# Input stage of a two-layer mLSTM and differential-attention trunk: rotation of the scaled-input staging buffers and placement of the square scratch

A Trainium2 kernel in raw Bass, reviewed for correctness before it was run.

## The reference

~~~python
import math
import jax, jax.numpy as jnp
from jax import lax
import numpy as np
D_MODEL = 1024
BATCH = 1
SEQ = 1024
DEPTH = 2
N_MIXERS = 3
EPS = 1e-6
D_FF = 4 * D_MODEL
MLSTM_HEADS = 4
MLSTM_DV = D_MODEL // MLSTM_HEADS
MLSTM_DQK = MLSTM_DV // 2
MLSTM_CHUNK = 128
GATE_SOFTCAP = 15.0
MLSTM_QK = MLSTM_HEADS * MLSTM_DQK
MLSTM_IN = 2 * MLSTM_QK + 2 * D_MODEL + 2 * MLSTM_HEADS
DIFF_HEADS = 8
DIFF_DH = D_MODEL // (2 * DIFF_HEADS)
DIFF_DV = 2 * DIFF_DH
Q_BLOCK = 128
ROPE_THETA = 10000.0
SSD_INNER = 2 * D_MODEL
SSD_HEADDIM = 64
SSD_HEADS = SSD_INNER // SSD_HEADDIM
SSD_GROUPS = 8
SSD_STATE = 128
SSD_CONV = 4
SSD_CHUNK = 128
SSD_BC = SSD_GROUPS * SSD_STATE
SSD_CONV_DIM = SSD_INNER + 2 * SSD_BC
SSD_IN = SSD_INNER + SSD_CONV_DIM + SSD_HEADS
kernel_name = 'hybrid_mlstm_diffattn_ssd_trunk'
def rmsnorm(x, g):
    xf = x.astype(jnp.float32)
    y = xf * lax.rsqrt(jnp.mean(xf * xf, axis=-1, keepdims=True) + EPS)
    return (y * g.astype(jnp.float32)).astype(x.dtype)
def softcap(x, cap):
    return cap * jnp.tanh(x / cap)
def rope_tables(seq, dim):
    inv = ROPE_THETA ** (-jnp.arange(0, dim, 2, dtype=jnp.float32) / dim)
    ang = jnp.arange(seq, dtype=jnp.float32)[:, None] * inv[None, :]
    return jnp.cos(ang), jnp.sin(ang)
def apply_rope(x, cos, sin):
    half = x.shape[-1] // 2
    shp = (cos.shape[0],) + (1,) * (x.ndim - 3) + (half,)
    c = cos.reshape(shp).astype(x.dtype)
    s = sin.reshape(shp).astype(x.dtype)
    x1, x2 = x[..., :half], x[..., half:]
    return jnp.concatenate([x1 * c - x2 * s, x2 * c + x1 * s], axis=-1)
def sq_relu_mlp(u, w_up, w_down):
    return jnp.square(jax.nn.relu(u @ w_up)) @ w_down
def mlstm_chunkwise(q, k, v, log_i, log_f):
    bsz, seq, nh, dqk = q.shape
    dv = v.shape[-1]
    L = MLSTM_CHUNK
    nc = seq // L
    def to_chunks(t):
        t = t.reshape((bsz, nc, L, nh) + t.shape[3:])
        return jnp.moveaxis(t, 3, 2)
    q, k, v = to_chunks(q), to_chunks(k), to_chunks(v)
    li, lf = to_chunks(log_i), to_chunks(log_f)
    b = jnp.cumsum(lf, axis=-1)
    b_last = b[..., -1]
    causal = jnp.tril(jnp.ones((L, L), dtype=bool))
    d_log = jnp.where(causal, b[..., :, None] - b[..., None, :] + li[..., None, :], -jnp.inf)
    w_log = b_last[..., None] - b + li
    m_loc = jnp.max(w_log, axis=-1)
    w = jnp.exp(w_log - m_loc[..., None])
    c_loc = jnp.einsum('bchs,bchsk,bchsv->bchkv', w, k, v)
    n_loc = jnp.einsum('bchs,bchsk->bchk', w, k)
    def step(carry, inp):
        c_st, n_st, m_st = carry
        bl, ml, cl, nl = inp
        m_new = jnp.maximum(bl + m_st, ml)
        a_old = jnp.exp(bl + m_st - m_new)
        a_loc = jnp.exp(ml - m_new)
        c_new = a_old[..., None, None] * c_st + a_loc[..., None, None] * cl
        n_new = a_old[..., None] * n_st + a_loc[..., None] * nl
        return (c_new, n_new, m_new), (c_st, n_st, m_st)
    init = (jnp.zeros((bsz, nh, dqk, dv), jnp.float32),
            jnp.zeros((bsz, nh, dqk), jnp.float32),
            jnp.zeros((bsz, nh), jnp.float32))
    xs = (jnp.moveaxis(b_last, 1, 0), jnp.moveaxis(m_loc, 1, 0),
          jnp.moveaxis(c_loc, 1, 0), jnp.moveaxis(n_loc, 1, 0))
    _, (c_in, n_in, m_in) = lax.scan(step, init, xs)
    c_in = jnp.moveaxis(c_in, 0, 1)
    n_in = jnp.moveaxis(n_in, 0, 1)
    m_in = jnp.moveaxis(m_in, 0, 1)
    a_inter = b + m_in[..., None]
    m_t = jnp.maximum(a_inter, jnp.max(d_log, axis=-1))
    p = jnp.exp(d_log - m_t[..., None]) * jnp.einsum('bchld,bchsd->bchls', q, k)
    scale = jnp.exp(a_inter - m_t)
    num = jnp.einsum('bchls,bchsv->bchlv', p, v) + scale[..., None] * jnp.einsum('bchld,bchdv->bchlv', q, c_in)
    den = jnp.sum(p, axis=-1) + scale * jnp.einsum('bchld,bchd->bchl', q, n_in)
    h = num / jnp.maximum(jnp.abs(den), jnp.exp(-m_t))[..., None]
    return jnp.moveaxis(h, 2, 3).reshape(bsz, seq, nh, dv)
def mlstm_mixer(u, w_in, b_gate, norm_g, w_out):
    bsz, seq, _ = u.shape
    nh = MLSTM_HEADS
    f32 = jnp.float32
    splits = [MLSTM_QK, 2 * MLSTM_QK, 2 * MLSTM_QK + D_MODEL,
              2 * MLSTM_QK + 2 * D_MODEL, 2 * MLSTM_QK + 2 * D_MODEL + nh]
    q, k, v, o, ig, fg = jnp.split(u @ w_in, splits, axis=-1)
    bg = b_gate.astype(f32)
    log_i = softcap(ig.astype(f32) + bg[:nh], GATE_SOFTCAP)
    log_f = jax.nn.log_sigmoid(softcap(fg.astype(f32) + bg[nh:], GATE_SOFTCAP))
    hs = mlstm_chunkwise(
        q.reshape(bsz, seq, nh, MLSTM_DQK).astype(f32) * (MLSTM_DQK ** -0.5),
        k.reshape(bsz, seq, nh, MLSTM_DQK).astype(f32),
        v.reshape(bsz, seq, nh, MLSTM_DV).astype(f32),
        log_i, log_f)
    hs = rmsnorm(hs, norm_g.reshape(nh, MLSTM_DV)).reshape(bsz, seq, D_MODEL)
    out = (jax.nn.sigmoid(o.astype(f32)) * hs).astype(u.dtype)
    return out @ w_out
def diff_attention_mixer(u, w_in, lam, norm_g, w_out, layer_idx):
    bsz, seq, _ = u.shape
    nb = seq // Q_BLOCK
    q, k, v = jnp.split(u @ w_in, 3, axis=-1)
    cos, sin = rope_tables(seq, DIFF_DH)
    q = apply_rope(q.reshape(bsz, seq, DIFF_HEADS, 2, DIFF_DH), cos, sin)
    k = apply_rope(k.reshape(bsz, seq, DIFF_HEADS, 2, DIFF_DH), cos, sin)
    v = v.reshape(bsz, seq, DIFF_HEADS, DIFF_DV).transpose(0, 2, 1, 3)
    k = k.transpose(0, 2, 3, 1, 4)
    q_blocks = q.reshape(bsz, nb, Q_BLOCK, DIFF_HEADS, 2, DIFF_DH).transpose(1, 0, 3, 4, 2, 5)
    lam_init = 0.8 - 0.6 * math.exp(-0.3 * layer_idx)
    lf = lam.astype(jnp.float32)
    lam_val = jnp.exp(jnp.sum(lf[0] * lf[1])) - jnp.exp(jnp.sum(lf[2] * lf[3])) + lam_init
    key_pos = jnp.arange(seq)
    scale = DIFF_DH ** -0.5
    def block(args):
        qb, start = args
        s = jnp.einsum('bhcqd,bhckd->bhcqk', qb, k).astype(jnp.float32) * scale
        mask = key_pos[None, :] <= (start + jnp.arange(Q_BLOCK))[:, None]
        p = jax.nn.softmax(jnp.where(mask, s, -jnp.inf), axis=-1)
        a = p[:, :, 0] - lam_val * p[:, :, 1]
        return jnp.einsum('bhqk,bhkv->bhqv', a.astype(v.dtype), v)
    o = lax.map(block, (q_blocks, jnp.arange(nb) * Q_BLOCK))
    o = o.transpose(1, 0, 3, 2, 4).reshape(bsz, seq, DIFF_HEADS, DIFF_DV)
    o = rmsnorm(o, norm_g) * (1.0 - lam_init)
    return o.reshape(bsz, seq, D_MODEL) @ w_out
def causal_depthwise_conv(x, w, b):
    ch = x.shape[-1]
    y = lax.conv_general_dilated(
        x, w.reshape(SSD_CONV, 1, ch).astype(x.dtype), window_strides=(1,),
        padding=[(SSD_CONV - 1, 0)], dimension_numbers=('NWC', 'WIO', 'NWC'),
        feature_group_count=ch)
    return y + b.astype(x.dtype)
def ssd_chunked(x, dt, A, Bm, Cm):
    bsz, seq, nh, hp = x.shape
    ng, ns = Bm.shape[2], Bm.shape[3]
    r = nh // ng
    L = SSD_CHUNK
    nc = seq // L
    x = x.reshape(bsz, nc, L, ng, r, hp)
    dt = dt.reshape(bsz, nc, L, ng, r)
    Bm = Bm.reshape(bsz, nc, L, ng, ns)
    Cm = Cm.reshape(bsz, nc, L, ng, ns)
    cum = jnp.cumsum(dt * A.reshape(ng, r), axis=2)
    cum_t = jnp.moveaxis(cum, 2, -1)
    causal = jnp.tril(jnp.ones((L, L), dtype=bool))
    decay = jnp.exp(jnp.where(causal, cum_t[..., :, None] - cum_t[..., None, :], -jnp.inf))
    xdt = x * dt[..., None]
    cb = jnp.einsum('bclgn,bcsgn->bcgls', Cm, Bm)
    y_diag = jnp.einsum('bcgls,bcgrls,bcsgrp->bclgrp', cb, decay, xdt)
    decay_to_end = jnp.exp(cum[:, :, -1:] - cum)
    states = jnp.einsum('bclgn,bclgr,bclgrp->bcgrpn', Bm, decay_to_end, xdt)
    chunk_decay = jnp.exp(cum[:, :, -1])
    def step(s, inp):
        st, dec = inp
        return dec[..., None, None] * s + st, s
    init = jnp.zeros((bsz, ng, r, hp, ns), jnp.float32)
    _, s_in = lax.scan(step, init, (jnp.moveaxis(states, 1, 0), jnp.moveaxis(chunk_decay, 1, 0)))
    s_in = jnp.moveaxis(s_in, 0, 1)
    y_off = jnp.einsum('bclgn,bcgrpn,bclgr->bclgrp', Cm, s_in, jnp.exp(cum))
    return (y_diag + y_off).reshape(bsz, seq, nh, hp)
def ssd_mixer(u, w_in, conv_w, conv_b, dt_bias, A_log, D_skip, norm_g, w_out):
    bsz, seq, _ = u.shape
    f32 = jnp.float32
    z, xbc, dt = jnp.split(u @ w_in, [SSD_INNER, SSD_INNER + SSD_CONV_DIM], axis=-1)
    xbc = jax.nn.silu(causal_depthwise_conv(xbc, conv_w, conv_b))
    xs, Bm, Cm = jnp.split(xbc, [SSD_INNER, SSD_INNER + SSD_BC], axis=-1)
    xs = xs.reshape(bsz, seq, SSD_HEADS, SSD_HEADDIM).astype(f32)
    Bm = Bm.reshape(bsz, seq, SSD_GROUPS, SSD_STATE).astype(f32)
    Cm = Cm.reshape(bsz, seq, SSD_GROUPS, SSD_STATE).astype(f32)
    dt = jax.nn.softplus(dt.astype(f32) + dt_bias.astype(f32))
    A = -jnp.exp(A_log.astype(f32))
    y = ssd_chunked(xs, dt, A, Bm, Cm) + D_skip.astype(f32)[:, None] * xs
    y = y.reshape(bsz, seq, SSD_INNER).astype(u.dtype) * jax.nn.silu(z)
    y = rmsnorm(y.reshape(bsz, seq, SSD_GROUPS, SSD_INNER // SSD_GROUPS),
                norm_g.reshape(SSD_GROUPS, SSD_INNER // SSD_GROUPS)).reshape(bsz, seq, SSD_INNER)
    return y @ w_out
def setup_inputs(seed: int = 0) -> dict:
    key = jax.random.key(seed)
    ks = list(jax.random.split(key, 24))
    f32 = jnp.float32
    n_a, n_b, n_c = (len(range(m, DEPTH, N_MIXERS)) for m in range(N_MIXERS))
    res_scale = (2 * DEPTH) ** -0.5
    def dense(k, shape, fan_in, scale=1.0):
        return jax.random.normal(k, shape, f32) * (scale * fan_in ** -0.5)
    def gain(k, shape):
        return 1.0 + 0.02 * jax.random.normal(k, shape, f32)
    x = jax.random.normal(ks[0], (BATCH, SEQ, D_MODEL), f32)
    ln_mix = gain(ks[1], (DEPTH, D_MODEL))
    ln_mlp = gain(ks[2], (DEPTH, D_MODEL))
    w_up = dense(ks[3], (DEPTH, D_MODEL, D_FF), D_MODEL)
    w_down = dense(ks[4], (DEPTH, D_FF, D_MODEL), D_FF, res_scale)
    ln_f = gain(ks[5], (D_MODEL,))
    mlstm_w_in = dense(ks[6], (n_a, D_MODEL, MLSTM_IN), D_MODEL)
    mlstm_b_gate = jnp.concatenate([
        0.1 * jax.random.normal(ks[7], (n_a, MLSTM_HEADS), f32),
        jax.random.uniform(ks[8], (n_a, MLSTM_HEADS), f32, 3.0, 6.0)], axis=-1)
    mlstm_norm = gain(ks[9], (n_a, D_MODEL))
    mlstm_w_out = dense(ks[10], (n_a, D_MODEL, D_MODEL), D_MODEL, res_scale)
    diff_w_in = dense(ks[11], (n_b, D_MODEL, 3 * D_MODEL), D_MODEL)
    diff_lam = 0.1 * jax.random.normal(ks[12], (n_b, 4, DIFF_DH), f32)
    diff_norm = gain(ks[13], (n_b, DIFF_DV))
    diff_w_out = dense(ks[14], (n_b, D_MODEL, D_MODEL), D_MODEL, res_scale)
    ssd_w_in = dense(ks[15], (n_c, D_MODEL, SSD_IN), D_MODEL)
    ssd_conv_w = dense(ks[16], (n_c, SSD_CONV, SSD_CONV_DIM), SSD_CONV)
    ssd_conv_b = 0.02 * jax.random.normal(ks[17], (n_c, SSD_CONV_DIM), f32)
    dt0 = jnp.exp(jax.random.uniform(ks[18], (n_c, SSD_HEADS), f32, math.log(1e-3), math.log(1e-1)))
    ssd_dt_bias = dt0 + jnp.log(-jnp.expm1(-dt0))
    ssd_A_log = jnp.log(jax.random.uniform(ks[19], (n_c, SSD_HEADS), f32, 1.0, 16.0))
    ssd_D = 1.0 + 0.1 * jax.random.normal(ks[20], (n_c, SSD_HEADS), f32)
    ssd_norm = gain(ks[21], (n_c, SSD_INNER))
    ssd_w_out = dense(ks[22], (n_c, SSD_INNER, D_MODEL), SSD_INNER, res_scale)
    return {'x': x, 'ln_mix': ln_mix, 'ln_mlp': ln_mlp, 'w_up': w_up, 'w_down': w_down, 'ln_f': ln_f,
            'mlstm_w_in': mlstm_w_in, 'mlstm_b_gate': mlstm_b_gate, 'mlstm_norm': mlstm_norm,
            'mlstm_w_out': mlstm_w_out, 'diff_w_in': diff_w_in, 'diff_lam': diff_lam,
            'diff_norm': diff_norm, 'diff_w_out': diff_w_out, 'ssd_w_in': ssd_w_in,
            'ssd_conv_w': ssd_conv_w, 'ssd_conv_b': ssd_conv_b, 'ssd_dt_bias': ssd_dt_bias,
            'ssd_A_log': ssd_A_log, 'ssd_D': ssd_D, 'ssd_norm': ssd_norm, 'ssd_w_out': ssd_w_out}
def reference(x, ln_mix, ln_mlp, w_up, w_down, ln_f,
              mlstm_w_in, mlstm_b_gate, mlstm_norm, mlstm_w_out,
              diff_w_in, diff_lam, diff_norm, diff_w_out,
              ssd_w_in, ssd_conv_w, ssd_conv_b, ssd_dt_bias, ssd_A_log, ssd_D, ssd_norm, ssd_w_out):
    h = x
    for i in range(DEPTH):
        kind, j = i % N_MIXERS, i // N_MIXERS
        u = rmsnorm(h, ln_mix[i])
        if kind == 0:
            mix = mlstm_mixer(u, mlstm_w_in[j], mlstm_b_gate[j], mlstm_norm[j], mlstm_w_out[j])
        elif kind == 1:
            mix = diff_attention_mixer(u, diff_w_in[j], diff_lam[j], diff_norm[j], diff_w_out[j], i)
        else:
            mix = ssd_mixer(u, ssd_w_in[j], ssd_conv_w[j], ssd_conv_b[j], ssd_dt_bias[j],
                            ssd_A_log[j], ssd_D[j], ssd_norm[j], ssd_w_out[j])
        h = h + mix
        h = h + sq_relu_mlp(rmsnorm(h, ln_mlp[i]), w_up[i], w_down[i])
    return rmsnorm(h, ln_f)
_drawn_inputs = setup_inputs
def setup_inputs(seed=0):
    import zlib
    import numpy as np
    out = dict(_drawn_inputs(seed))
    spreads = {}
    factors = {'ln_mix': 4.089,
     'ln_mlp': 3.487,
     'ln_f': 2.709,
     'mlstm_norm': 8.0,
     'diff_lam': 3.256,
     'diff_norm': 8.0}
    for name, (base, spread) in spreads.items():
        noise = np.random.default_rng([zlib.crc32(name.encode()), seed]).standard_normal(out[name].shape)
        drawn = base * np.exp(spread * noise) if base else spread * noise
        out[name] = __import__('jax').numpy.asarray(drawn.astype(out[name].dtype))
    for name, factor in factors.items():
        out[name] = (out[name] * factor).astype(out[name].dtype)
    return out
~~~

## The kernel before

This version failed with a data race:

~~~text
RaceCondition: Single-core race (core 0)
WRITE(sq) without proper synchronization with prior op READ(sq) which is DVE instruction #7, but this WRITE is only synchronized with DVE instructions through #4.
Prior Instruction I-12954 : DVE TensorTensor wait:S[emit_hi]>=2 out=[dt.float32r@one_lo0_set:[[4096, 128], [512, 4], [1, 128]]] in=[dt.float32@sq_set:[[1024, 128], [1, 512]], dt.float32@one_hi0_set:[[4096, 128], [512, 4], [1, 128]]] op=AluOpType.subtract  update:S[act_ready]++1
Current Instruction I-12957 : DVE TensorTensor wait:S[xt_done]>=3 out=[dt.float32@sq_set:[[1024, 128], [1, 1024]]] in=[dt.float32@aps_set:[[2048, 128], [1, 1024]], dt.float32@gains_set:[[49, 128], [1, 8], [0, 128]]] op=AluOpType.mult  update:S[x_scaled]++1
~~~

Parts that the change does not touch are left out, as marked.

~~~python
import math
import concourse.bass as bass
from concourse import mybir
from contextlib import ExitStack
import numpy as np
D = 1024
S = 1024
P = 128
NT = D // P
HALF = S // 2
NB = S // P
DFF = 4 * D
MH = 4
MV = D // MH
MQ = MV // 2
AH = 8
EPS = 1e-6
CAP = 15.0
NEG = -1e30
BATCHES = [-(-(m + 1) // 3) for m in range(NB)]
BEFORE = [sum(BATCHES[:m]) for m in range(NB)]
BATCH = sum(BATCHES)
RSQRT_LINKS = 9
FEED_AT = [(2, 0, 0), (2, 3, 2), (2, 2, 2), (1, 2, 2), (1, 2, 2), (0, 2, 1), (1, 2, 1), (1, 2, 1),
           (1, 3, 4)]
FEED = 3 * 16
FEED_LAST_AT = [(3, 0, 0), (2, 2, 2), (1, 2, 1), (1, 1, 1), (1, 1, 0), (0, 1, 0), (1, 1, 0), (1, 1, 0),
                (1, 3, 3)]
FEED_LAST = 2 * 16
assert sum(map(sum, FEED_AT[:NB])) < 40
SWAP_AT = [1, 3]
MAP = [slice(0, 64), slice(64, 128)]
LAM_INIT = 0.8 - 0.6 * math.exp(-0.3 * 1)
# ... lines 34 to 58 left out
def trunk(nc, x, ln_mix, ln_mlp, w_up, w_down, ln_f, m_w_in, m_b, m_norm, m_w_out,
          a_w_in, a_lam, a_norm, a_w_out, cos_t, sin_t, out):
    f32, f32r, i32 = mybir.dt.float32, mybir.dt.float32r, mybir.dt.int32
    ALU, ACT, AX = mybir.AluOpType, mybir.ActivationFunctionType, mybir.AxisListType
    ds = bass.ds
    G_GATE = 0
    G_MIX = [1, 1 + 24 + 8]
    G_OUT = [g + 24 for g in G_MIX]
    LATE = [MV // P, 1]
    EARLY = [NT - n for n in LATE]
    EARLY_AT = [[3, 4, 5, 6, 7, 8], [3, 4, 5, 6, 7, 8, 8]]
    HID_OUT = [0, 2 * LATE[0]]
    def tokens(role):
        return 2 - role
    UNITS = 8
    STAGES = 7
    UP_A = ["a11", "a12u", "s", "s", "a21", "s", "a22u"]
    DOWN_A = ["a11", "s", "s", "a21", "s", "a22d", "a12d"]
    ADDS = 8
# ... lines 78 to 87 left out
    UP_ADDS = DOWN_ADDS = {"s1": 0, "s3": 2, "s2": 4, "s4": 6}
    def added_at(layer, unit, which, q):
        return ADDS * (UNITS * layer + unit) + UP_ADDS[which] + q + 1
    B_FIRST = 2 * NT // 2
    B_UNIT = 2 * STAGES
    B_LAYER = B_FIRST + 2 * 5 + 4 * B_UNIT
# ... lines 94 to 100 left out
    T_LAYER = 8 * 5
# ... lines 102 to 107 left out
    ORDER = [(role, j, t) for role in (2, 1) for j in (1, 0) for t in range(4)]
    H_FIRST = [0, 4]
# ... lines 110 to 116 left out
    B_LOADS = {}
# ... lines 118 to 121 left out
    B_SAVES = {}
# ... lines 123 to 125 left out
    hspill = nc.dram_tensor("hspill", [P, NT, S], f32, kind="Internal").ap()
    xs = nc.dram_tensor("xs", [STAGES, P, 2, 4, HALF], f32, kind="Internal").ap()
    with ExitStack() as ctx:
        def sem(name):
            return ctx.enter_context(nc.semaphore(name))
        def sb(name, shape, dt=f32, stack=ctx):
            return stack.enter_context(nc.sbuf_tensor(name, shape, dt))
        h = sb("h", [P, NT, S])
        rstd_bc = sb("rstd_bc", [P, 2, HALF])
        acc = sb("acc", [P, 2, HALF])
        with ExitStack() as s:
            a12d = sb("a12d", [P, 4, HALF], stack=s)
        relu = sb("relu", [P, 2, HALF])
        sq = sb("sq", [P, 2, HALF])
        ident = sb("ident", [P, P])
        ones = sb("ones", [P, P])
# ... lines 142 to 171 left out
        with ExitStack() as s:
            x_tok = sb("x_tok", [P, NB, D], stack=s)
        with ExitStack() as s:
            m_next = sb("m_next", [P, 4, S], stack=s)
            m_cur = sb("m_cur", [P, 4, S], stack=s)
            mo = sb("mo", [P, 2, S], stack=s)
            nm = sb("nm", [P, 2, HALF], stack=s)
            vt = sb("vt", [P, 2, MV + 1], stack=s)
# ... lines 180 to 182 left out
        with ExitStack() as s:
            a_next = sb("a_next", [P, 3, S], stack=s)
            swap = sb("swap", [P, 2, S], stack=s)
            q_hi = sb("q_hi", [P, 2, S], f32r, stack=s)
            q_lo = sb("q_lo", [P, 2, S], f32r, stack=s)
            k_st = sb("k_st", [P, 2, S], f32r, stack=s)
            cosb = sb("cosb", [P, S], stack=s)
            sinb = sb("sinb", [P, S], stack=s)
            ee = sb("ee", [P, 2, S], stack=s)
            at = sb("at", [P, NB, P], stack=s)
        b_ring = [sb(f"b_ring{j}", [P, 2, 4, HALF], f32r) for j in range(3)]
        a11 = sb("a11", [P, 4, HALF])
        a0_hi = sb("a0_hi", [P, NT, P], f32r)
        a0_lo = sb("a0_lo", [P, NT, P], f32r)
        A_HI = [a0_hi, w_hi[:, 1], w_hi[:, 0]]
        A_LO = [a0_lo, w_lo[:, 1], w_lo[:, 0]]
        RAW = {"a11": a11, "a12u": a12u, "a12d": a12d, "a21": a21, "a22u": a22u, "a22d": a22d, "s": s_blk}
        HID = {(1, 1): h11, (1, 2): h12, (2, 1): h21, (2, 2): h22}
        def half_of(block, q):
            return block[:, :, 2 * q * P:(2 * q + 2) * P]
        def tiles_of(block, q):
            return block[:, 2 * q:2 * q + 2]
        def kt_view(t):
            return t.rearrange("p (k n) c -> p k (n c)", n=2)
        def h_block(i, role, q):
            half = tokens(role)
            t = 4 * (i - 1) + 2 * q
            return h[:, t:t + 2, half * HALF:(half + 1) * HALF]
        def flat(t):
            return t.rearrange("p a b -> p (a b)")
        sc, rowsel, rows = sq, relu, flat(acc[:, :, :])
        mv_cur, mk_cur, mq_cur = m_cur[:, 0:2], m_cur[:, 2], m_cur[:, 3]
        kw, em, pm, qs = (cb[:, 2 * j:2 * j + 2] for j in range(4))
        selrow = flat(cb[:, :, :])
        hnf = flat(hn[:, :, :])
        g_z = flat(rowsel[:, :, :])
        g_ti, g_tf, g_ex = (flat(sc[q:q + MH]) for q in (0, 32, 64))
        g_nlf, g_afloor, g_akey, g_astate = (flat(nm[q:q + MH]) for q in (0, 32, 64, 96))
        g_li, g_nb = hnf[0:MH, 0:S], hnf[0:MH, S:2 * S]
        g_m = m_cur[0:MH, 0]
        g_out = m_cur[:, 1]
        gain = gains[:, 0:5 * NT].rearrange("p (e t) -> p e t", t=NT)
        ROW = [0, 2, 1, 3, 4]
        mgain = gains[:, 5 * NT:6 * NT]
        gain_rows = relu[0:6 * NT + 1, 1, 0:P]
        vtok = relu[:, :, :].rearrange("p a b -> p (a b)").rearrange("p (n d) -> p n d", d=P)
        o8 = sq[:, :, :].rearrange("p a b -> p (a b)").rearrange("p (n d) -> p n d", d=P)
        dps = ctx.enter_context(nc.psum_tensor("dps", [P, 2, HALF], f32))
        aps = ctx.enter_context(nc.psum_tensor("aps", [P, 4, HALF], f32))
        mps = ctx.enter_context(nc.psum_tensor("mps", [P, 2, HALF], f32))
        def x_pair(n):
            b = 2 * (n % 2)
            return aps[:, b:b + 2].rearrange("p a (k c) -> p (a k) c", c=P)
        def x_scaled_at(n):
            return (sq if n % 2 == 0 else acc)[:, :, :].rearrange("p a (k c) -> p (a k) c", c=P)
        def token_piece(t, n, j):
            return t[j][:, n // 4, :, (n % 4) * P:(n % 4 + 1) * P]
        def x_bank(q):
            return aps[:, 2 * q:2 * q + 2]
        def z_bank(q):
            return (dps if q == 0 else mps)[:, 0:2]
        def out_bank(n, j):
            return [aps[:, j], aps[:, 2 + j], dps[:, j]][n % 3]
        gain_ld, const_ld, cs_ld = sem("gain_ld"), sem("const_ld"), sem("cs_ld")
        gain_done, gain_ready = sem("gain_done"), sem("gain_ready")
        gate_split, z_ready = sem("gate_split"), sem("z_ready")
        gate_ld = sem("gate_ld")
        x_ld = [sem(f"x_ld{d}") for d in range(NT)]
        w_ld = [sem("w_ld0"), sem("w_ld1")]
        w_split = sem("w_split")
        const_ok = sem("const_ok")
        half_done = sem("half_done")
        evac = sem("evac")
        act_ready = sem("act_ready")
        emit_hi = sem("emit_hi")
        hid_ready = sem("hid_ready")
        raw_ld = {n: sem(f"{n}_ld") for n in ("a11", "a12u", "a12d", "a21", "a22u", "a22d")}
        a_added, a_hi, a_ready = sem("a_added"), sem("a_hi"), sem("a_ready")
        b_hi, b_ready = sem("b_hi"), sem("b_ready")
        b_ld = [sem(f"b_ld{j}") for j in range(3)]
        b_saved = [sem(f"b_saved{j}") for j in range(3)]
        x12_ready, t_ready = sem("x12_ready"), sem("t_ready")
        hs_done = sem("hs_done")
        p1_read, p2_read, p5_read, u2_read = sem("p1_read"), sem("p2_read"), sem("p5_read"), sem("u2_read")
        u3_read, p3_read, p4_read = sem("u3_read"), sem("p3_read"), sem("p4_read")
        relu_ready, h_ready = sem("relu_ready"), sem("h_ready")
        bc_read = sem("bc_read")
        y_early_hi, y_early = sem("y_early_hi"), sem("y_early")
        ysplit = sem("ysplit")
        xt_done, x_scaled, x_squared = sem("xt_done"), sem("x_scaled"), sem("x_squared")
        h_first, h_rest = sem("h_first"), sem("h_rest")
        ss_done = sem("ss_done")
        rstd_ready, bc_done = sem("rstd_ready"), sem("bc_done")
        spilled = sem("spilled")
        reloaded = [sem("early_reloaded"), sem("late_reloaded")]
        dve_chain, act_chain, pool_chain = sem("dve_chain"), sem("act_chain"), sem("pool_chain")
        lam_sums, lam_exp = sem("lam_sums"), sem("lam_exp")
        gate_act, gate_dve = sem("gate_act"), sem("gate_dve")
        gt_done, gates_ready = sem("gt_done"), sem("gates_ready")
        rowsel_ready, rb_done, nm_ready = sem("rowsel_ready"), sem("rb_done"), sem("nm_ready")
        sig_ready = sem("sig_ready")
        a_done, v_ready, e_ready, p_ready = sem("a_done"), sem("v_ready"), sem("e_ready"), sem("p_ready")
        n_done, st_ready, num_out = sem("n_done"), sem("st_ready"), sem("num_out")
        hy_ready = sem("hy_ready")
        hy_done, y_out = sem("hy_done"), sem("y_out")
        swapped = [sem("q_swapped"), sem("k_swapped")]
        pool_rot, rot_ready, qk_hi, qk_ready = sem("pool_rot"), sem("rot_ready"), sem("qk_hi"), sem("qk_ready")
        q_lo_ready, q_repeated = sem("q_lo_ready"), sem("q_repeated")
        vt_done, vt_ready = sem("vt_done"), sem("vt_ready")
# ... lines 292 to 300 left out
        def _(sp):
# ... lines 302 to 308 left out
            def load_x(start, end):
                for n in range(start, end):
                    sp.dma_start(x_tok[:, n], x_v[:, n]).then_inc(x_ld[n], 16)
            load_x(0, 1)
            for row, src in ((0, ln_mix), (2 * NT, ln_mlp), (4 * NT, ln_f), (5 * NT, m_norm), (6 * NT, a_norm)):
# ... lines 314 to 324 left out
            def mixer_loads(layer):
                def six(i, first=False):
                    g = G_MIX[layer] + 6 * i
                    for p in range(6):
# ... lines 329 to 346 left out
                        if first and p == 1:
# ... lines 348 to 350 left out
                            else:
                                sp.wait_ge(act_ready, 48)
                            sp.dma_start(hspill, h[:, :, :]).then_inc(spilled, 16)
                six(0, True)
# ... lines 355 to 390 left out
            def mlp_loads(layer):
# ... lines 392 to 403 left out
                save_b(layer, 2)
                sp.wait_ge(act_ready, 16 * (2 * layer + 2))
                load_a("a12d", down_block(layer, 0, 1, 2))
                a11_free(layer, 0)
# ... lines 408 to 571 left out
        def _(pe):
# ... lines 573 to 601 left out
            def sum_half(half, to=mps):
                for j in range(4 * half, 4 * half + 4):
                    last = nc.tensor.matmul(to[:, 0, j:j + 1], acc[:, half, (j % 4) * P:(j % 4 + 1) * P],
                                            ones[:, 0:1], start=True, stop=True)
                return last
            def sum_squares(e, to=mps):
                pe.wait_ge(act_ready, 16 * (e + 1))
                sum_half(0, to)
                sum_half(1, to).then_inc(ss_done, 1)
# ... lines 611 to 617 left out
            def first_panel(g, e):
                half_panel(g, g % 2, 0, *one, act_ready, 16 * e)
                sum_squares(e)
                half_panel(g, g % 2, 1, *one, act_ready, 16 * e,
                           hook=lambda: broadcast_rstd(e))
            def panels(g, slot0, n, hi, lo, ready=None, base=0, skip=0):
# ... lines 624 to 627 left out
            UP_OUT = ["x", "z", "z", "x", "x", "z", "x"]
            DOWN_OUT = ["x", "z", "x", "x", "z", "x", "z"]
            UP_NEW = [True, True, True, False, False, False, False]
            DOWN_NEW = [True, True, False, False, False, False, True]
# ... lines 632 to 727 left out
            def x_transposes(n):
# ... lines 729 to 732 left out
                for d in range(NT):
                    last = nc.tensor.transpose(x_pair(n)[:, d], x_tok[:, n, d * P:(d + 1) * P], ident[:, :])
                last.then_inc(xt_done, 1)
            def gate_half(half, hook=None):
                pe.wait_ge(act_ready, 8 * (half + 1))
                for d in range(NT):
                    rh, rl = (piece(v, d, half) for v in one)
# ... lines 740 to 907 left out
            pe.wait_ge(p2_read, read_at(1, UNITS - 1, 1))
            pe.wait_ge(act_ready, 16 * 4 + 8)
            sum_half(0)
            for n in range(2):
                out_block(n)
            pe.wait_ge(act_ready, 16 * 5)
            sum_half(1).then_inc(ss_done, 1)
            for n in range(2, NB):
                out_block(n)
        @block.scalar
        def _(act):
# ... lines 919 to 922 left out
            def emit(e, d, half, n, ready, value):
                cut = slice(half * HALF, (half + 1) * HALF)
                act.wait_ge(ready, value)
                act.wait_ge(act_ready, n - 1)
                src = h[:, d, cut]
                last = nc.scalar.activation(sq[:, half], src, ACT.Square)
                if half == tokens(1):
                    last = nc.scalar.activation(b_ring[d // 4][:, 0, d % 4], src, ACT.Copy,
# ... lines 931 to 1018 left out
            def square(layer, c, block, q):
# ... lines 1020 to 1023 left out
                t = tiles_of([h11, h22, h12, h21][block], q)
                nc.scalar.activation(t, t, ACT.Square).then_inc(h_ready, 1)
            def last_emit(layer, n):
                e = 2 * layer + 2 if layer == 0 else 4
# ... lines 1028 to 1034 left out
                else:
                    act.wait_ge(act_ready, 16 * e + n - 1)
                nc.scalar.activation(a11[:, n % 2], h[:, d, cut], ACT.Square)
                if e == 4:
                    to = h[:, d, cut]
# ... lines 1040 to 1071 left out
                            b_split(layer, unit + 1, 0, 0)
                            b_split(layer, unit + 1, 0, 1)
                        elif (s, q) == (6, 1):
                            b_split(layer, unit + 1, 1, 0)
                        if ps == 1:
                            square(layer, c, 0, pq)
                        elif ps == 4:
                            square(layer, c, 1, pq)
                        elif ps == 5:
                            square(layer, c, 2, pq)
                        elif ps == 6:
                            square(layer, c, 3, pq)
            def down(layer, c):
                unit = 2 * c + 1
                for s in range(STAGES):
                    for q in range(2):
                        a_split(layer, unit, 2 * s + q + 2)
                        if (s, q) == (0, 0):
                            square(layer, c, 3, 1)
                            b_split(layer, unit, 1, 1)
                        elif (s, q) == (0, 1):
                            b_split(layer, unit, 2, 0)
                        elif (s, q) == (1, 0):
                            b_split(layer, unit, 2, 1)
                        elif (s, q) == (1, 1):
                            b_split(layer, unit, 3, 0)
                        elif (s, q) == (2, 0):
                            b_split(layer, unit, 3, 1)
                            b_split(layer, unit, 4, 0)
                        elif (s, q) == (2, 1):
                            b_split(layer, unit, 4, 1)
                        elif (s, q) == (3, 1):
                            b_split(layer, unit, 5, 0)
                        elif (s, q) == (4, 0):
                            b_split(layer, unit, 5, 1)
                        elif (s, q) == (4, 1):
                            b_split(layer, unit, 6, 0)
                        elif (s, q) == (5, 0):
                            b_split(layer, unit, 6, 1)
                        if c == 3:
                            last_emits(layer, s, q)
            def last_emits(layer, s, q):
                at = {(4, 0): (0, 2), (4, 1): (2, 4), (5, 0): (4, 6), (5, 1): (6, 8), (6, 0): (8, 10),
                      (6, 1): (10, 16)}.get((s, q), (0, 0))
                for n in range(*at):
                    last_emit(layer, n)
            def mlp(layer):
                for c in range(4):
                    up(layer, c)
                    down(layer, c)
            for n in range(NB):
                act.wait_ge(x_ld[n], 16)
                if n >= 2:
                    act.wait_ge(x_squared, n - 1)
                nc.scalar.activation(mo[:, n % 2], x_tok[:, n], ACT.Square,
                                     accum_out=small[:, 3, n:n + 1]).then_inc(x_squared, 1)
                act.wait_ge(x_scaled, n + 1)
                if n not in H_FIRST:
                    nc.scalar.activation(h[:, :, n * P:(n + 1) * P], x_pair(n), ACT.Copy).then_inc(h_rest, 1)
                for j in range(2):
                    nc.scalar.activation(token_piece(one[0], n, j), x_scaled_at(n)[:, 4 * j:4 * j + 4],
                                         ACT.Copy).then_inc(emit_hi, 1)
            act.wait_ge(z_ready, 3)
            ch.link(nc.scalar.activation(g_ti, g_z[0:MH], ACT.Tanh, scale=1.0 / CAP, bias=gbias[0:MH, 1:2]))
            ch.link(nc.scalar.activation(g_tf, g_z[32:32 + MH], ACT.Tanh, scale=1.0 / CAP,
                                         bias=gbias[32:32 + MH, 1:2]))
            ch.link(nc.scalar.activation(g_ex, g_tf, ACT.Exp, scale=-CAP))
            nc.scalar.activation(g_nlf, g_ex, ACT.Ln, bias=1.0)
            nc.scalar.activation(g_li, g_ti, ACT.Copy, scale=CAP).then_inc(gate_act, 1)
            act.wait_ge(lam_sums, 1)
            nc.scalar.activation(lamc[:, 0:2], lamc[:, 2:4], ACT.Exp).then_inc(lam_exp, 1)
            act.wait_ge(gate_dve, 1)
            nc.scalar.activation(g_out[32:32 + MH], g_afloor, ACT.Exp)
            nc.scalar.activation(g_out[64:64 + MH], g_akey, ACT.Exp)
            nc.scalar.activation(rows[32:32 + MH], g_astate, ACT.Exp, scale=-1.0)
            nc.scalar.activation(rows[0:MH], g_m, ACT.Copy, scale=-1.0).then_inc(gate_act, 1)
            act.wait_ge(gates_ready, 1)
            def mlstm_core(hd):
                g = G_MIX[0] + 6 * hd
                act.wait_ge(evac, 2 * (g + 6))
                nc.scalar.activation(mo[:, :, :], mo[:, :, :], ACT.Sigmoid).then_inc(sig_ready, 1)
                act.wait_ge(nm_ready, hd + 1)
                for s in range(NB + 1):
                    if s < NB:
                        c, n, b = s, 8 * hd + s, s % 2
                        act.wait_ge(a_done, n + 1)
                        if c >= 2:
                            act.wait_ge(n_done, n - 1)
                        nc.scalar.activation(kw[:, b], aps[:, b, 0:P], ACT.Copy, scale=cols[:, 2, c, ds(hd, 1)])
                        nc.scalar.activation(vt[:, b, 0:MV], aps[:, b, P:3 * P], ACT.Copy).then_inc(v_ready, 1)
                        if c >= 2:
                            act.wait_ge(p_ready, n - 1)
                        nc.scalar.activation(em[:, b], nm[:, c // 4, (c % 4) * P:(c % 4 + 1) * P], ACT.Exp,
                                             bias=cols[:, 0, c, ds(hd, 1)]).then_inc(e_ready, 1)
                    if s >= 1:
                        c, n, b = s - 1, 8 * hd + s - 1, (s - 1) % 2
                        act.wait_ge(n_done, n + 1)
                        nc.scalar.activation(hn[:, c], aps[:, 2 + b, 0:MV + 1], ACT.Copy)
                        nc.scalar.activation(mps[:, 1, b * MV:(b + 1) * MV], aps[:, 2 + b, 0:MV], ACT.Square,
                                             accum_out=small[:, 3, c:c + 1]).then_inc(num_out, 1)
            with act.Fori(0, MH) as hd:
                mlstm_core(hd)
            split_y(0)
            emissions(1, G_OUT[0])
            mlp(0)
            act.wait_ge(hs_done, half_stage(0, UNITS - 1, 6, 1))
            act.wait_ge(act_ready, 16 * 3)
            act.dma_start(cosb[:, :], cos_t).then_inc(cs_ld, 16)
            act.dma_start(sinb[:, :], sin_t).then_inc(cs_ld, 16)
# ... lines 1181 to 1199 left out
            def exponentials(hd, m):
                n, w = 8 * hd + m, P * (m + 1)
                for c in range(2):
                    act.wait_ge(max_ready, 2 * n + c + 1)
                    if m >= 1 and c == 0:
                        act.wait_ge(t_done, BATCH * hd + BEFORE[m])
                    nc.scalar.activation(ee[:, c, 0:w], flat(aps[:, 2 * c:2 * c + 2])[:, 0:w],
                                         ACT.Exp, bias=small[:, 7 + c, m:m + 1],
                                         accum_out=small[:, 9 + c, m:m + 1]).then_inc(exp_done, 1)
# ... lines 1209 to 1215 left out
            def attention_core(hd, more):
                for s in range(1, NB + 1):
# ... lines 1218 to 1236 left out
                    nc.scalar.activation(o8[:, m], mps[:, 0, 3 * P:4 * P], ACT.Copy,
                                         scale=small[:, 11, m:m + 1])
                    nc.scalar.activation(acc[:, b, 0:P], mps[:, 0, 3 * P:4 * P], ACT.Square,
                                         scale=small[:, 11, m:m + 1],
                                         accum_out=small[:, 3, m:m + 1]).then_inc(o_out, 1)
# ... lines 1242 to 1263 left out
        def _(dve):
            ch = Chain(dve, dve_chain)
            def emit(e, d, half, n):
                cut = slice(half * HALF, (half + 1) * HALF)
                dve.wait_ge(emit_hi, n + 1)
                nc.vector.tensor_tensor(acc[:, half], acc[:, half], sq[:, half], ALU.add).then_inc(act_ready, 1)
                if half == tokens(1):
                    ring = b_ring[d // 4]
# ... lines 1272 to 1284 left out
            def norm(e, sums=mps):
# ... lines 1286 to 1292 left out
                if e in (0, 2):
                    dve.wait_ge(bc_done, e + 1)
                    nc.vector.tensor_copy(rstd_bc[:, 0], aps[:, 0])
                    ch.link(nc.vector.tensor_copy(rstd_bc[:, 1], aps[:, 1]))
            def take(g, half, dst, scale=1.0):
                dve.wait_ge(half_done, 2 * g + half + 1)
                nc.vector.scalar_tensor_tensor(dst, dps[:, half], scale, rstd_bc[:, half], ALU.mult,
                                               ALU.mult).then_inc(evac, 1)
            def add_h(g, d, half):
# ... lines 1302 to 1316 left out
            def out_product(layer):
                nc.vector.memset(acc[:, :, :], 0.0)
                for d in range(NT):
                    late = d >= EARLY[layer]
# ... lines 1321 to 1386 left out
            def up_add(layer, unit, s, q):
# ... lines 1388 to 1401 left out
                else:
                    half = tokens(1)
                    nc.vector.scalar_tensor_tensor(tiles_of(h21, q), x_bank(q), 0.0,
                                                   rstd_bc[:, half:half + 1].broadcast_to([P, 2, HALF]),
                                                   ALU.max, ALU.mult).then_inc(p4_read, 1)
            def up_relu(layer, unit, s, q):
# ... lines 1408 to 1414 left out
                else:
                    dve.wait_ge(p3_read, n)
                    t, half = tiles_of(h12, q), tokens(2)
                nc.vector.scalar_tensor_tensor(t, t, 0.0, rstd_bc[:, half:half + 1].broadcast_to([P, 2, HALF]),
                                               ALU.max, ALU.mult).then_inc(relu_ready, 1)
            def down_add(layer, unit, s, q):
# ... lines 1421 to 1429 left out
            def mlp_rstd(layer):
                dve.wait_ge(bc_done, 2 * layer + 2)
                ch.link(nc.vector.tensor_copy(rstd_bc[:, :, :], mps[:, 0:2]))
                nc.vector.memset(acc[:, :, :], 0.0).then_inc(bc_read, 1)
            def up(layer, c):
                unit = 2 * c
# ... lines 1436 to 1508 left out
                        elif (s, q) == (2, 1):
                            b_rest(layer, unit, 4, 1)
                        elif (s, q) == (3, 0):
                            later_t(layer, unit, 3, 0)
                        elif (s, q) == (3, 1):
                            later_t(layer, unit, 3, 1)
                            b_rest(layer, unit, 5, 0)
                        elif (s, q) == (4, 0):
                            b_rest(layer, unit, 5, 1)
                        elif (s, q) == (4, 1):
                            b_rest(layer, unit, 6, 0)
                        elif (s, q) == (5, 0):
                            b_rest(layer, unit, 6, 1)
                        if c == 3:
                            last_emits(layer, s, q)
                if c == 3:
                    down_add(layer, unit, 6, 1)
                    for n in range(14, 16):
                        last_emit(layer, n)
            def last_emit(layer, n):
                e = 2 if layer == 0 else 4
                role, j, t = ORDER[n]
                d, half = 4 * j + t, tokens(role)
                cut = slice(half * HALF, (half + 1) * HALF)
                dve.wait_ge(emit_hi, 16 * e + n + 1)
                if n > 0:
                    dve.wait_ge(act_ready, 16 * e + n)
                add = nc.vector.tensor_tensor(acc[:, half], acc[:, half], a11[:, n % 2], ALU.add)
                if e == 4:
                    add.then_inc(act_ready, 1)
                else:
                    nc.vector.scalar_tensor_tensor(piece(one[1], d, half), h[:, d, cut], gain[:, ROW[e], d:d + 1],
                                                   piece(one[0], d, half).bitcast(f32), ALU.mult,
                                                   ALU.subtract).then_inc(act_ready, 1)
            def last_emits(layer, s, q):
                at = {(4, 0): (0, 2), (4, 1): (2, 4), (5, 0): (4, 6), (5, 1): (6, 8), (6, 0): (8, 10),
                      (6, 1): (10, 14)}.get((s, q), (0, 0))
                for n in range(*at):
                    last_emit(layer, n)
            def mlp(layer):
                for c in range(4):
                    up(layer, c)
                    down(layer, c)
            def x_rest(n):
                dve.wait_ge(emit_hi, 2 * n + 2)
                for j in range(2):
                    nc.vector.tensor_tensor(token_piece(one[1], n, j), x_scaled_at(n)[:, 4 * j:4 * j + 4],
                                            token_piece(one[0], n, j).bitcast(f32),
                                            ALU.subtract).then_inc(act_ready, 1)
            dve.wait_ge(gain_done, 1)
            nc.vector.tensor_copy(gains[:, :], mps[:, 1, 0:6 * NT + 1]).then_inc(gain_ready, 1)
            dve.wait_ge(gain_ready, 1)
            for n in range(NB):
                dve.wait_ge(xt_done, n + 1)
                nc.vector.tensor_tensor(x_scaled_at(n), x_pair(n),
                                        gain[:, ROW[0]].unsqueeze(2).broadcast_to([P, NT, P]),
                                        ALU.mult).then_inc(x_scaled, 1)
                if n in H_FIRST:
                    nc.vector.tensor_copy(h[:, :, n * P:(n + 1) * P], x_pair(n)).then_inc(h_first, 1)
                if n == 0:
                    dve.wait_ge(gate_ld, 32)
                    ch.link(nc.vector.tensor_copy(w_hi[:, 0], w_raw[:, 0]))
                    nc.vector.tensor_tensor(w_lo[:, 0], w_raw[:, 0], w_hi[:, 0].bitcast(f32),
                                            ALU.subtract).then_inc(gate_split, 1)
                if n >= 1:
                    x_rest(n - 1)
            x_rest(NB - 1)
            def gate_take(half):
                dve.wait_ge(half_done, 2 * half + 1)
                nc.vector.tensor_copy(g_z[0:32 + MH, half * HALF:(half + 1) * HALF],
                                      dps[0:32 + MH, half]).then_inc(evac, 1)
            gate_take(0)
            norm(0)
            gate_take(1)
            dve.wait_ge(evac, 2)
            def mlstm_takes(hd, start, end):
                dsts = [(m_next[:, 0], 1.0), (m_next[:, 1], 1.0), (m_next[:, 2], 1.0),
                        (m_next[:, 3], MQ ** -0.5), (mo[:, 0], 1.0), (mo[:, 1], 1.0)]
                for u in range(start, end):
                    if u % 8 == 7:
                        (dst, scale), half = dsts[u // 16], (u // 8) % 2
                        take(G_MIX[0] + 6 * hd + u // 16, half, dst[:, half * HALF:(half + 1) * HALF], scale)
            for half in range(2):
                z = g_z[0:32 + MH, half * HALF:(half + 1) * HALF]
                nc.vector.tensor_tensor(z, z, rstd_bc[0:32 + MH, half], ALU.mult).then_inc(z_ready, 1)
            dve.wait_ge(const_ld, 16 * 3)
            nc.vector.tensor_scalar(gbias[0:4, 1:2], gbias[0:4, 0:1], 1.0 / CAP, None, ALU.mult)
            nc.vector.tensor_scalar(gbias[32:36, 1:2], gbias[32:36, 0:1], 1.0 / CAP, None,
                                    ALU.mult).then_inc(z_ready, 1)
            pairs = selrow[:, 0:P]
            ch.link(nc.vector.tensor_tensor(pairs[:, 0:64], lam[:, 0], lam[:, 1], ALU.mult))
            ch.link(nc.vector.tensor_tensor(pairs[:, 64:128], lam[:, 2], lam[:, 3], ALU.mult))
            nc.vector.tensor_reduce(lamc[:, 2:4], pairs.rearrange("p (a b) -> p a b", a=2),
                                    AX.X, ALU.add).then_inc(lam_sums, 1)
            nc.vector.tensor_scalar(again[:, 0:1], gains[:, 6 * NT:6 * NT + 1], 1.0 - LAM_INIT, None, ALU.mult)
            nc.vector.memset(g_out, 0.0)
            nc.vector.memset(rows, 0.0)
            nc.vector.memset(vt[:, :, MV:MV + 1], 1.0)
            nc.vector.memset(mst[:, 0:1], 0.0)
            mlstm_takes(0, 0, 16)
            dve.wait_ge(gate_act, 1)
            chunk = [slice(c * P, (c + 1) * P) for c in range(NB)]
            for c in range(NB):
                last = nc.vector.tensor_tensor_scan(out=g_nb[:, chunk[c]], data0=g_nlf[:, chunk[c]],
                                                    data1=g_nlf[:, chunk[c]], initial=0.0,
                                                    op0=ALU.add, op1=ALU.max)
            ch.link(last)
            g_g = g_out[0:MH]
            ch.link(nc.vector.tensor_tensor(g_g, g_li, g_nb, ALU.add))
# ... lines 1618 to 1638 left out
            def mlstm_core(hd, feed):
                dve.wait_ge(evac, 2 * (G_MIX[0] + 6 * hd + 4))
                nc.vector.tensor_scalar(flat(rowsel[:, :, :]), rows, ident[:, ds(hd, 1)], None,
                                        ALU.mult).then_inc(rowsel_ready, 1)
                nc.vector.tensor_scalar(selrow, rows, ident[:, ds(hd + 32, 1)], None,
# ... lines 1644 to 1695 left out
                for half in range(2):
                    for j in range(2):
                        cut = slice(half * HALF, (half + 1) * HALF)
                        nc.vector.scalar_tensor_tensor(h[:, ds(2 * hd + j, 1), cut].rearrange("p a b -> p (a b)"),
                                                       aps[:, 2 * j + half], mgain[:, ds(2 * hd + j, 1)],
                                                       mo[:, j, cut], ALU.mult, ALU.mult).then_inc(y_out, 1)
                dve.wait_ge(y_out, 4 * hd + 4)
            PER_HEAD = 9 + RSQRT_LINKS
# ... lines 1704 to 1739 left out
            def mask_and_max(hd, m):
                n, w = 8 * hd + m, P * (m + 1)
                for c in range(2):
                    dve.wait_ge(s_done, 2 * n + c + 1)
                    diag = aps[:, 2 * c + m // 4, (m % 4) * P:(m % 4 + 1) * P]
                    ch.link(nc.vector.tensor_tensor(diag, diag, mask_qk[:, :], ALU.add))
                    nc.vector.tensor_reduce(small[:, 7 + c, m:m + 1], flat(aps[:, 2 * c:2 * c + 2])[:, 0:w],
                                            AX.X, ALU.max, negate=True).then_inc(max_ready, 1)
            def combine(hd, m):
# ... lines 1749 to 1756 left out
            def attention_core(hd, feed, more, plan=FEED_AT):
# ... lines 1758 to 1774 left out
                for half in range(2):
                    nc.vector.tensor_scalar(flat(h[:, ds(hd, 1), half * HALF:(half + 1) * HALF]),
                                            mps[:, half], again[:, 0:1], None, ALU.mult).then_inc(oy_out, 1)
                if more:
# ... lines 1779 to 1787 left out
            PER_HEAD = 2 + 4 * NB + RSQRT_LINKS
# ... lines 1789 to 1805 left out
_INS = ["x", "ln_mix", "ln_mlp", "w_up", "w_down", "ln_f", "mlstm_w_in", "mlstm_b_gate", "mlstm_norm",
        "mlstm_w_out", "diff_w_in", "diff_lam", "diff_norm", "diff_w_out"]
def kernel(**inputs):
# ... lines 1809 to 1814 left out
    for name, a in given:
        arrays[f"in_{name}"] = a
        args.append(nc.dram_tensor(f"in_{name}", a.shape, mybir.dt.from_np(a.dtype), kind="ExternalInput").ap())
    args.append(nc.dram_tensor("out", (1, S, D), mybir.dt.float32, kind="ExternalOutput").ap())
# ... lines 1819 to 1821 left out
~~~

## The change

The input stage transposes each 128-token block of x into PSUM, scales it by the first norm gain, and splits it into float32r high and low parts for the gate and mixer matmuls. The change rotates the scaled block over three SBUF buffers (`sq`, `acc`, `mo[:, 0]`) instead of two. From the fourth block on, the vector engine waits until the low-part subtractions of the buffer's previous user have finished. The scalar engine's throwaway squares move to `mo[:, 1]` and `rstd_bc`, which are idle at that point, so that `mo[:, 0]` is free to be the third buffer.

~~~diff
--- before.py
+++ after.py
@@ -233,9 +233,11 @@
         def x_pair(n):
             b = 2 * (n % 2)
             return aps[:, b:b + 2].rearrange("p a (k c) -> p (a k) c", c=P)
         def x_scaled_at(n):
-            return (sq if n % 2 == 0 else acc)[:, :, :].rearrange("p a (k c) -> p (a k) c", c=P)
+            if n % 3 == 2:
+                return mo[:, 0].rearrange("p (k c) -> p k c", c=P)
+            return [sq, acc][n % 3][:, :, :].rearrange("p a (k c) -> p (a k) c", c=P)
         def token_piece(t, n, j):
             return t[j][:, n // 4, :, (n % 4) * P:(n % 4 + 1) * P]
         def x_bank(q):
             return aps[:, 2 * q:2 * q + 2]
@@ -1122,9 +1124,9 @@
             for n in range(NB):
                 act.wait_ge(x_ld[n], 16)
                 if n >= 2:
                     act.wait_ge(x_squared, n - 1)
-                nc.scalar.activation(mo[:, n % 2], x_tok[:, n], ACT.Square,
+                nc.scalar.activation(flat(rstd_bc[:, :, :]) if n % 2 else mo[:, 1], x_tok[:, n], ACT.Square,
                                      accum_out=small[:, 3, n:n + 1]).then_inc(x_squared, 1)
                 act.wait_ge(x_scaled, n + 1)
                 if n not in H_FIRST:
                     nc.scalar.activation(h[:, :, n * P:(n + 1) * P], x_pair(n), ACT.Copy).then_inc(h_rest, 1)
@@ -1559,8 +1561,10 @@
             nc.vector.tensor_copy(gains[:, :], mps[:, 1, 0:6 * NT + 1]).then_inc(gain_ready, 1)
             dve.wait_ge(gain_ready, 1)
             for n in range(NB):
                 dve.wait_ge(xt_done, n + 1)
+                if n >= 3:
+                    dve.wait_ge(act_ready, 2 * (n - 2))
                 nc.vector.tensor_tensor(x_scaled_at(n), x_pair(n),
                                         gain[:, ROW[0]].unsqueeze(2).broadcast_to([P, NT, P]),
                                         ALU.mult).then_inc(x_scaled, 1)
                 if n in H_FIRST:
~~~

## The check

The check is the build for the chip, then a run in the instruction-level simulator with its race detector on. The run must end, and the outputs must be finite and agree with the reference within bounds. The ways it can end:

A. it passes
B. a data race: two accesses to the same memory (SBUF, PSUM or DRAM) that nothing orders, a PSUM bank conflict among them
C. a semaphore race: a wait that different increments can meet, or an increment or clear that is not ordered with a wait and can change what the wait sees
D. deadlock or hang: instructions wait on each other for ever, whether the build finds the cycle, the simulator stops, or the run times out
E. NaN or inf turns up in an output or on the way
F. wrong values: finite, but they differ from the reference by more than the check allows
G. a read of memory that was never written or still holds another tile's data, or an access out of bounds
H. the build refuses the kernel: no space, an operand or instruction that the hardware rules do not allow, or a check of the builder such as low-precision accumulation
I. the chip stops the program with an error

## The review, before the run

**The old fault.** `x_scaled_at(2)` wrote `sq` while `x_rest(0)`, also on the vector engine, had no completed wait behind it. The Trainium skill (VectorE: DVE Perf Modes) says that back-to-back vector instructions are not a data fence, and the detector treats them so.

**Reuse of the three buffers.** Blocks 0, 3, 6 use `sq`; 1, 4, 7 use `acc`; 2, 5 use `mo[:, 0]`. Trip n overwrites the buffer of block n-3, which `x_rest(n-3)` read in trip n-2.
- `x_rest` adds 2 to `act_ready` per block, so blocks 0 to n-3 make 2(n-2). That is exactly `dve.wait_ge(act_ready, 2 * (n - 2))`.
- At n=3 it waits for 2 (block 0), at n=7 for 10 (blocks 0 to 4). By trip n, increments up to 2(n-1) have been issued, so the wait cannot block on a later instruction.
- Every `act_ready` increment in the shown code comes from the vector engine in order, so no other increment can satisfy the wait.

**Scalar-engine reads of the same buffers.** Both copies of block n-3 increment `emit_hi`. `x_rest(n-3)` waits for `2 * (n - 3) + 2` before it subtracts, so the overwrite at trip n follows those reads too. The read side waits for `x_scaled >= n + 1`.

**Square scratch.** Even trips write `mo[:, 1]`, odd trips `rstd_bc`. The same buffer returns two trips later, and `act.wait_ge(x_squared, n - 1)` covers trips 0 to n-2. No square touches `mo[:, 0]` any more. The `accum_out` columns are distinct.

**`rstd_bc` afterwards.** Its first shown real writer is `norm(0)` on the vector engine. The last square into it is trip 7. `x_rest(7)` waits for `emit_hi >= 16`, and those copies follow that square in the scalar queue. The order holds whatever the hidden lines of `norm` wait for.

**`mo` afterwards.** The next writer is `take` through `mlstm_takes`, after `dve.wait_ge(evac, 2)`. Both `gate_take` increments follow every `x_rest`, so the vector engine's own reads of `mo[:, 0]` are covered. The scalar read of block 5 and the square of trip 6 are covered through `emit_hi`.

**Aliasing.** `x_tok` takes 32 KiB per partition. `m_next` and `m_cur` fill that same range, so `mo` begins just past it and does not overlap `x_tok`. It shares space with `b_ring[2]`, which belongs to the MLP phase. The old version already wrote both halves of `mo` in this loop. `rstd_bc` is allocated from the outer stack, and no shown view aliases it.

**Last users of `sq` and `acc`.** Block 6 still ends in `sq` and block 7 in `acc`. The gate code that reuses them as `sc` and `rows` sees the same final state.

**PSUM.** `x_pair` is unchanged. The scalar copy to `h` waits for `x_scaled`, and blocks 0 and 4 are copied by the vector engine itself. `broadcast_rstd(0)` reuses `aps` banks 0 and 1, but it should need `norm(0)`, which stands after `x_rest(7)`.

**Shapes and numerics.** `mo[:, 0]` becomes [128, 8, 128], matching the other two views. `flat(rstd_bc)` and `mo[:, 1]` are both [128, 1024], matching `x_tok[:, n]`. The arithmetic is unchanged and every scratch byte read is written first.

**Deadlock.** The added wait depends only on earlier vector instructions and the scalar copies of block n-3, which need only `x_scaled(n-3)`.

**Least trust.** The earlier run stopped at block 2, so it says nothing about the steps behind it. These include the hidden waits in `x_transposes` for n>=3, the hidden part of `norm(0)`, and the `spilled` guard on `h` in layer 0. A second unordered access there would be the likeliest failure.

Chances: A 0.70, B 0.15, C 0.02, D 0.04, E 0.01, F 0.04, G 0.01, H 0.02, I 0.01.

Forecast: A

## The result

The version passed the check. It also gave the right result on a Trainium2 chip.

## Why

**The old race, located.** The failing write waited for `S[xt_done]>=3`, which is `dve.wait_ge(xt_done, n + 1)` at n=2. The earlier read waited for `S[emit_hi]>=2` and wrote to `one_lo0`, so it is the j=0 subtraction of `x_rest(0)`. Counting vector instructions gives the same: gains copy #1, block 0's multiply #2, the `h` copy #3, the `w_hi` copy #4, the `w_lo` subtraction #5, block 1's multiply #6, then #7. With two buffers, block 2 returned to `sq` just after `x_rest(0)` was issued. The last wait on the vector engine's own work covered #4, the `ch.link` instruction.

**The added wait.** Block n now takes the buffer of block n-3. Each `x_rest` adds 2 to `act_ready`, all from the vector engine in order. `dve.wait_ge(act_ready, 2 * (n - 2))` therefore means that blocks 0 to n-3 are fully subtracted. At n=3 it waits for 2 and at n=7 for 10.

Before the multiply of trip n, `x_rest(0)` to `x_rest(n-2)` are issued, which makes 2(n-1) increments. The wait asks for 2 fewer, so the newest pair need not have finished. `2 * (n - 3)` would wait for 0 at n=3 and leave block 0's subtractions unordered by any wait shown. `2 * n` would wait for 6 at n=3, and `x_rest(2)` stands after that wait in the same queue, so the loop would hang. Neither variant was run.

**Scalar reads.** The high-part copies of block n-3 also read the buffer. `x_rest` waits for `2 * n + 2` on `emit_hi` before it subtracts, so the same `act_ready` wait carries those reads.

**The square scratch had to move.** Block 2 now lies in `mo[:, 0]`. The old scratch, `mo[:, n % 2]`, would have written that half on even trips. Of the vector engine's work, the scalar engine's square of trip 4 waits only for `x_scaled >= 4`. `x_rest(2)` comes after the fourth multiply on the vector engine, so the square could overwrite block 2 while it was still being read. With `flat(rstd_bc[:, :, :]) if n % 2 else mo[:, 1]` no square touches `mo[:, 0]`. This slip was not run.

**The borrowed buffers are handed back.** The last square into `rstd_bc` is trip 7. The high-part copies of block 7 follow it in the scalar queue and bring `emit_hi` to 16. `x_rest(7)` waits for 16 before `norm(0)` writes `rstd_bc`. For `mo`, the calls of `mlstm_takes` that write it (u from 64 up) are in lines left out. The first call, `mlstm_takes(0, 0, 16)`, writes `m_next[:, 0]`. It stands after `dve.wait_ge(evac, 2)`, whose first two increments come from `gate_take`, after every `x_rest`, and the calls that write `mo` come later in the same queue.

**The end state is the same.** Block 6 is in `sq` and block 7 in `acc`, as before. The arithmetic and the PSUM pairs did not change.

**What the evidence decides.** The earlier run decides that the reuse without a wait is reported. The pass decides that the detector reports no further race in this version, the lines left out included. No run separates the parts of the fix. A third buffer alone, two buffers with a wait, and the wait without the moved scratch were not run. The numeric margin and the time cost of the wait are not shown either.

## On a chip

The simulator's race detector judges ordering by semaphores, so its pass leaves the chip's real timing and arithmetic open; here the chip run gave the right result. The Trainium skill, VectorE: DVE Perf Modes, measures stale data in unfenced read-after-write on that engine, but the old hazard was a write after a read, and whether it would have gone wrong on silicon was not run.

## The review in hindsight

The review forecast a pass, and it passed. The deciding step was the count under the reuse heading: 2(n-2) increments mean that blocks 0 to n-3 are subtracted, and 2(n-1) are already issued by trip n. That closed the reported race and showed that the added wait cannot block on a later vector instruction.

The second useful step followed the borrowed scratch to its next owner. It carried trip 7's square into `rstd_bc` through `emit_hi >= 16` to `norm(0)`, without needing the lines of `norm` that are left out.

The doubt kept for `x_transposes`, `norm(0)` and the `spilled` guard was reasonable, since the earlier run had stopped at block 2. The run closed it. The review did not say outright what leaving the squares in `mo[:, n % 2]` would have done, but it did check that no square touches `mo[:, 0]`.

## What to carry to other kernels

When a rotation gains a buffer, recount the distance between reuses and check that the wait covers every reader of the previous user, even where reader and writer share an engine. Where all the increments come from the waiting queue, compare the value with those issued before the wait: too low leaves the race, and more than were issued hangs. When a buffer is borrowed for the rotation, move every other use out of it and trace each one to the buffer's next owner.
